# A change to a kernel

A Trainium2 kernel in raw Bass. Each change is traced through the code before it is run; then its result is given, and at the end why.

## The inputs

From the reference program:

~~~python
D_MODEL = 1024
BATCH = 1
SEQ = 1024
DEPTH = 1
DEC_BATCH = 8
DEC_SEQ = 16
PAST_LEN = 512
CHUNK = 64
N_META = 16
EPS = 1e-6
POOL_GROUPS = 4
POOL_WINDOWS = (2, 4, 8, 16)
POOL_GROUP_DIM = D_MODEL // POOL_GROUPS
POOL_WIDTH = POOL_GROUPS * POOL_GROUP_DIM
POOL_STATE = max(POOL_WINDOWS) - 1
N_HEADS = 8
N_KV_HEADS = 2
HEAD_DIM = D_MODEL // N_HEADS
KV_REP = N_HEADS // N_KV_HEADS
Q_WIDTH = N_HEADS * HEAD_DIM
KV_WIDTH = N_KV_HEADS * HEAD_DIM
N_IDX_HEADS = 4
IDX_DIM = 64
IDX_TOPK = 256
IDX_W_SCALE = (N_IDX_HEADS * IDX_DIM) ** -0.5
ATTN_SCALE = HEAD_DIM ** -0.5
QUERY_BLOCK = 128
ROPE_THETA = 500000.0
ROT_FRACTION = 4
IN_WIDTHS = (POOL_WIDTH, Q_WIDTH, KV_WIDTH, KV_WIDTH, N_IDX_HEADS * IDX_DIM, IDX_DIM, N_IDX_HEADS, D_MODEL, D_MODEL)
SPLIT_POINTS = tuple(int(s) for s in np.cumsum(IN_WIDTHS)[:-1])
IN_WIDTH = sum(IN_WIDTHS)
N_EXPERT_GROUPS = 4
EXPERTS_PER_GROUP = 8
N_EXPERTS = N_EXPERT_GROUPS * EXPERTS_PER_GROUP
EXPERT_TOPK = 2
def setup_inputs(seed: int = 0) -> dict:
    key = jax.random.key(seed)
    ks = jax.random.split(key, 22)
    def nrm(k, shape, scale=1.0):
        return jax.random.normal(k, shape, jnp.float32) * scale
    return {
        'x_prompt': nrm(ks[0], (BATCH, SEQ, D_MODEL)),
        'x_sample': nrm(ks[1], (DEC_BATCH, DEC_SEQ, D_MODEL)),
        'cache_k': nrm(ks[2], (DEPTH, DEC_BATCH, N_META + PAST_LEN, N_KV_HEADS, HEAD_DIM)),
        'cache_v': nrm(ks[3], (DEPTH, DEC_BATCH, N_META + PAST_LEN, N_KV_HEADS, HEAD_DIM)),
        'cache_idx_k': nrm(ks[4], (DEPTH, DEC_BATCH, N_META + PAST_LEN, IDX_DIM)),
        'state_pool': nrm(ks[5], (DEPTH, DEC_BATCH, POOL_STATE, POOL_WIDTH)),
        'meta_tokens': nrm(ks[6], (N_META, D_MODEL)),
        'norm_mix_g': 1.0 + nrm(ks[7], (DEPTH, D_MODEL), 0.01),
        'norm_ffn_g': 1.0 + nrm(ks[8], (DEPTH, D_MODEL), 0.01),
        'norm_final_g': 1.0 + nrm(ks[9], (D_MODEL,), 0.01),
        'w_in': nrm(ks[10], (DEPTH, D_MODEL, IN_WIDTH), D_MODEL ** -0.5),
        'w_pool': nrm(ks[11], (DEPTH, POOL_GROUPS, POOL_GROUP_DIM, POOL_GROUP_DIM), POOL_GROUP_DIM ** -0.5),
        'pool_scale': 1.0 + nrm(ks[12], (DEPTH, POOL_WIDTH), 0.01),
        'w_attn_out': nrm(ks[13], (DEPTH, Q_WIDTH, D_MODEL), Q_WIDTH ** -0.5),
        'w_out': nrm(ks[14], (DEPTH, D_MODEL, D_MODEL), D_MODEL ** -0.5),
        'w_router_group': nrm(ks[15], (DEPTH, D_MODEL, N_EXPERT_GROUPS), D_MODEL ** -0.5),
        'b_router_group': nrm(ks[16], (DEPTH, N_EXPERT_GROUPS), 0.01),
        'w_router_expert': nrm(ks[17], (DEPTH, D_MODEL, N_EXPERTS), D_MODEL ** -0.5),
        'b_router_expert': nrm(ks[18], (DEPTH, N_EXPERTS), 0.01),
        'w_expert_gate': nrm(ks[19], (DEPTH, N_EXPERTS, D_MODEL, D_EXPERT), D_MODEL ** -0.5),
        'w_expert_up': nrm(ks[20], (DEPTH, N_EXPERTS, D_MODEL, D_EXPERT), D_MODEL ** -0.5),
        'w_expert_down': nrm(ks[21], (DEPTH, N_EXPERTS, D_EXPERT, D_MODEL), D_EXPERT ** -0.5),
    }
def setup_inputs(seed=0):
    import zlib
    import numpy as np
    out = dict(_drawn_inputs(seed))
    spreads = {}
    factors = {}
    for name, (base, spread) in spreads.items():
        noise = np.random.default_rng([zlib.crc32(name.encode()), seed]).standard_normal(out[name].shape)
        drawn = base * np.exp(spread * noise) if base else spread * noise
        out[name] = jnp.asarray(drawn.astype(out[name].dtype))
    for name, factor in factors.items():
        out[name] = (out[name] * factor).astype(out[name].dtype)
    return out
~~~

## The kernel

This version passes the check below. Parts that the changes do not touch are left out, as marked.

~~~python
import math
from contextlib import ExitStack
import numpy as np
import concourse.bass as bass
from concourse import mybir
F32 = mybir.dt.float32
F32R = mybir.dt.float32r
BF16 = mybir.dt.bfloat16
I32 = mybir.dt.int32
U32 = mybir.dt.uint32
ALU = mybir.AluOpType
ACT = mybir.ActivationFunctionType
AX = mybir.AxisListType
P = 128
D = 1024
KD = D // P
META = 16
SEQ = 1024
DEC_B, DEC_S = 8, 16
PAST = 512
CHUNK = 64
NPT = SEQ // P
# ... lines 23 to 25 left out
SAMPLE0 = META + SEQ
EPS = 1e-6
HEADS, KVH, HD, REP = 8, 2, 128, 4
IH, ID = 4, 64
TOPK_P = 256
TOPK_S = (PAST + DEC_S) // 4
CACHE = META + PAST
SK = CACHE + DEC_S
# ... lines 34 to 55 left out
def build(nc, a):
    ctx = ExitStack()
    with ctx:
        def sb(name, shape, dt=F32):
            return ctx.enter_context(nc.sbuf_tensor(name, shape, dt))
        def sem(name):
            return ctx.enter_context(nc.semaphore(name))
# ... lines 63 to 98 left out
        RK = sb("region_kv", [P, 10240])
# ... lines 100 to 108 left out
        nbuf_t = sb("nbuf", [P, 1536])
# ... lines 110 to 161 left out
        def view(r, off, *dims):
            n = int(np.prod(dims))
            v = r[:, off:off + n]
            if len(dims) == 2:
                v = v.rearrange("p (a b) -> p a b", a=dims[0])
            if len(dims) == 3:
                v = v.rearrange("p (a b c) -> p a b c", a=dims[0], b=dims[1])
            return v
# ... lines 170 to 216 left out
        over_row = nbuf_t[:, 1504:1536].bitcast(I32)
# ... lines 218 to 232 left out
        qiB = view(RQ, 3088, IH, 640)
        kiC = view(RQ, 3088 + 2560, 4, SK)
        idxd = view(RQ, 7824, IH, 2, ID)
        NREL = 4
        rel = nbuf_t[:, :].rearrange("p (a b) -> p a b", a=NREL)
        vS = view(RK, 0, 10, 256)
        kT = view(RK, 2560, KVH, COLS)
        n_keys = [META + P * (i + 1) for i in range(NPT)]
        s_off = [4896 + sum(n_keys[:i]) for i in range(NPT)]
        sc = [RK[:, s_off[i]:s_off[i] + n_keys[i]] for i in range(NPT)]
        s_off_s = s_off[-1] + n_keys[-1]
        assert s_off_s + SK + 4 <= 10240
        sc_s = RK[:, s_off_s:s_off_s + SK + 4]
        qT = view(RQ, 0, HEADS, TOK)
        zT = view(RQ, 0, 2, COLS)
        wa = view(RQ, 2336, SAMPLE0)
        dT = view(RQ, 3376, 2, TOK)
        sg = view(RQ, 5680, 2, TOK)
        za, zb = view(RS, 0, DEC_B, 31), view(RS, 248, DEC_B, 31)
        nbuf = nbuf_t[:, :].rearrange("p (a b) -> p a b", a=6)
        nflat = nbuf_t[:, :]
        wpool = nflat[:, 0:1024].rearrange("p (g k d) -> p g k d", g=2, k=2)
        zs = nflat[:, 1024:1520].rearrange("p (a b c) -> p a b c", a=2, b=DEC_B)
        PB = [view(RT, 1520, REP, 1040), view(RT, 5680, REP, 1040)]
# ... lines 257 to 262 stand in the diff
        qsb = view(RH, 7376, 3, HEADS * DEC_S)
        wao_raw = [RK[:, 7168 - 3072 * q:7168 - 3072 * q + D].rearrange("p (k n) -> p k n", k=KD) for q in range(3)]
        mT = view(RH, 0, NT, KD, P)
        wout = view(RT, 0, KD, D)
        sB = view(RT, 8192, 2, TOK)
        mtmp = view(RT, 10496, 2, 384)
        x2 = view(RK, 0, NT, D)
        gffn = RK[:, 9216:10240]
        h2 = view(RT, 8192, 2, D)
        x2T = view(RT, 10240, KD, P)
# ... lines 273 to 282 left out
        hg = view(RT, 0, 3, D)
        hgT = view(RT, 3072, 2, KD, P)
        silu = view(RT, 5120, 2, P)
        actT = view(RT, 5376, 2, P)
        act_rows = view(RT, 10752, 2, P)
        ysb = view(RT, 5632, 3, D)
        y2 = [view(RW, 2048 * i, 2, D) for i in range(4)] + [view(RT, 8704, 2, D)] + [view(RQ, 2048 * i, 2, D) for i in range(4)]
# ... lines 290 to 324 left out
        f_flag = view(RT, 8192, OVER_J, NE)
        f_cum = view(RT, 8192 + NE * OVER_J, NE * OVER_J)
        f_one = view(RT, 8192 + 2 * NE * OVER_J, NE * OVER_J)
        f_junk = view(RT, 8192 + 3 * NE * OVER_J, NE * OVER_J)
        f_id = view(RT, 8192 + 4 * NE * OVER_J, 1)
        bank = [ctx.enter_context(nc.psum_tensor(f"bank{i}", [P, 512], F32)) for i in range(8)]
# ... lines 331 to 351 left out
        for n, (kind, b, c0, wd) in enumerate(PIECES):
# ... lines 353 to 359 left out
        IDX_KEYS = [[("ki", 0, tt)] + ([("qi", 0, tt)] if tt >= 2 else []) for tt in TILES["idx"]]
        ROPED = [key for keys in IDX_KEYS for key in keys]
        ROPED += [(kind, b, tt) for kind, b, _, _ in PIECES if kind in ("k", "q") for tt in TILES[kind]]
        RI = {key: i for i, key in enumerate(ROPED)}
        N_IDX = 18
        N_K = 28
        LOW_AT = {key: n for n, key in enumerate(key for key in ROPED[0:N_IDX] if key[2] < 9)}
        LAG = 3
        PER = 2
        RUN_Q = [(kind, b, tt) for kind, b, _, _ in PIECES if kind == "q" for tt in TILES[kind]]
        V_HEAD = 2
        def tcols(tt):
# ... lines 372 to 377 stand in the diff
            kind, b, tt = key
            if tt != TILES[kind][0]:
                return None
            return [n for n, pc in enumerate(PIECES) if pc[0:2] == (kind, b)][0]
        SCU = [(i, c, h) for i in range(1, NPT) for c in splits(n_keys[i], 384) for h in range(IH)]
        SCU += [(8, c, h) for c in splits(SK) for h in range(IH)]
        SC_PER_V = 9
        assert SC_PER_V * (10 - V_HEAD) >= len(SCU)
        PG = [("p", i, g) for i in reversed(range(NPT)) for g in range(KVH)]
# ... lines 387 to 395 left out
        def heads_of(x):
            return REP if x[0] == "p" else 1
        def chunks_of(x):
            return splits(n_keys[x[1]]) if x[0] == "p" else splits(SK)
        def trs_of(x):
            return x[1] + 2 if x[0] == "p" else 2
        U_AT = {x: sum(heads_of(y) for y in QO[:n]) for n, x in enumerate(QO)}
        S_AT = {x: sum(heads_of(y) * len(chunks_of(y)) for y in QO[:n]) for n, x in enumerate(QO)}
        T_AT = {x: sum(trs_of(y) for y in PO[:n]) for n, x in enumerate(PO)}
        O_AT = {x: n for n, x in enumerate(PO)}
        KEY_CHUNKS = splits(SAMPLE0)
# ... lines 407 to 410 left out
        def q_at(x):
            n = PG.index(x)
            return q_hi[n % 2] if n else q_hi_first, (slice(REP * x[2], REP * x[2] + REP), slice(x[1] * P, (x[1] + 1) * P)), n
        def slot_of(x):
            return (PG.index(x) if x[0] == "p" else x[1]) % 2
# ... lines 416 to 420 left out
        def probs_of(x, r):
            if x == PG[0]:
                return PB_FIRST[r]
            return PB[slot_of(x)][:, r, :] if x[0] == "p" else PBS[slot_of(x)]
# ... lines 425 to 435 left out
        def plan(st):
            nb = trs_of(PG[st]) if st >= 0 else 0
            todo = [(r, m) for r in range(REP) for m in range(len(chunks_of(PG[st + 1])))] if st + 1 < NPG else []
            out = []
            for j in range(nb):
                out.append([todo.pop(0) for _ in range(min(PER, len(todo)))])
            return nb, out, todo
# ... lines 443 to 467 left out
        pj_evac = sem("proj_evacuated")
        tr_done = sem("transposed")
# ... lines 470 to 486 left out
        u_done = sem("gated_pool_done")
        u_out = sems("gated_pool_out", 2)
        sb_out = sems("gate_b_out", 2)
        kb_in = sems("cache_in", 3)
        kb_new = sem("cache_new_keys")
        zero_ready = sem("zero_ready")
        qk_high = sem("queries_and_keys_high")
        qk_low = sem("queries_and_keys_rest")
        k_low1 = sem("second_keys_rest")
        a_s = sem("logits_done")
        a_sm = sem("logits_taken")
        a_max = sem("max_ready")
# ... lines 499 to 501 left out
        a_te = sem("probs_transposed_evacuated")
        a_o = sem("head_output_done")
# ... lines 504 to 569 left out
        def _(sp):
            def load_x(tt):
                c0, rows = tcols(tt)
# ... lines 573 to 581 left out
                sp.dma_start(stage(s if s < KD else s % 4, kk, wd),
                             w_v[:, kk * m:kk * (m + 1), c0:c0 + wd]).then_inc(staged(s)[0], 16)
            def load_piece(n):
                for m in range(W_STEPS[n]):
# ... lines 586 to 592 stand in the diff
                    sp.dma_start(dst, vS[0:rows, tt, :]).then_inc(v_out, 16)
                    return
                r = RI[key]
                sp.wait_ge(rope_done, r + 1)
# ... lines 597 to 620 left out
            def cache_in(b):
                if b >= 3:
                    sp.wait_ge(a_o, O_AT["s", b - 3, 0] + 1)
                s = b % 3
                v = vb[:, s, :].rearrange("p (j d) -> p j d", j=5)
# ... lines 626 to 629 left out
                sp.dma_start(v[16:32, 4, :], vS[16 * b:16 * b + 16, 9, :]).then_inc(kb_in[s], 16)
# ... lines 631 to 637 left out
            def load_x2(t):
                sp.dma_start(x2[:, t, :], a["xa"][META + P * t:META + P * (t + 1), :]).then_inc(tile_in[t], 16)
# ... lines 640 to 718 left out
        def _(pe):
            mm = nc.tensor.matmul
            def three(out, st_hi, st_lo, mv_hi, mv_lo, ready=None):
                for k in range(KD):
                    if ready is not None:
                        pe.wait_ge(ready, k + 1)
                    mm(out, st_hi(k), mv_hi(k), start=(k == 0), stop=False)
                    mm(out, st_hi(k), mv_lo(k), start=False, stop=False)
                    last = mm(out, st_lo(k), mv_hi(k), start=False, stop=(k == KD - 1))
                return last
            def bank_free(u):
                if u >= 4:
                    pe.wait_ge(pj_evac, u - 3)
                return bank[u % 4]
            def h_trans(tt):
                rows = tcols(tt)[1]
# ... lines 735 to 743 left out
            def proj_idx(tt):
                u = U["idx", 0, tt]
                o = 256 if tt == 0 else 0
                c0 = tcols(tt)[0]
                bk = bank_free(u)
                pe.wait_ge(h_ready, 2 * tt + 2)
                if tt == 0:
                    st_c = lambda t: t[:, :, c0:c0 + META]
                    out = bk[0:META, o:IDXW]
                else:
                    st_c = lambda t: t[:, :, c0:c0 + P]
                    out = bk[:, o:IDXW]
                three(out, lambda k: st_c(h_hi)[:, k, :], lambda k: st_c(h_lo)[:, k, :],
                      lambda k: w_ih[:, k, o:IDXW], lambda k: w_il[:, k, o:IDXW],
                      w_lo_done if tt == 0 else None).then_inc(pj_done, 1)
            def proj_nat(key):
                kind, b, tt = key
# ... lines 761 to 767 stand in the diff
            def trans(key):
                kind, b, tt = key
                if kind == "v":
                    return
                rows = tcols(tt)[1]
# ... lines 773 to 776 left out
                if r >= 2:
                    pe.wait_ge(tr_evac, r - 1)
                    if ROPED[r - 2] in LOW_AT:
                        pe.wait_ge(ix_low, LOW_AT[ROPED[r - 2]] + 1)
                bk = bank[4 + r % 2]
                src = nbuf[0:rows, r % 6, :]
                idn = ident[0:rows, 0:rows]
                if kind == "ki":
                    last = nc.tensor.transpose(bk[:, 0:rows], src[:, 0:P], idn)
                elif kind == "qi" and tt == 9:
                    for j in range(4):
                        last = nc.tensor.transpose(bk[:, j * P:(j + 1) * P],
                                                   idxd[:, j, :, :].rearrange("p u d -> p (u d)"), idn)
                else:
                    for j in range(2):
                        last = nc.tensor.transpose(bk[:, j * P:j * P + rows], src[:, j * P:(j + 1) * P], idn)
                last.then_inc(tr_done, 1)
# ... lines 794 to 802 left out
            def scores(s0, s1):
                for s in range(s0, min(s1, len(SCU))):
# ... lines 805 to 808 left out
                    if i < 8:
                        mm(b, qiS[i][:, h, :], ki_hi[:, c0:c1], start=True, stop=False)
                        last = mm(b, qiS[i][:, h, :], ki_lo[:, c0:c1], start=False, stop=True)
                    else:
                        for q in range(4):
                            last = mm(b, qiB[:, h, q * P:(q + 1) * P], kiC[:, q, c0:c1], start=(q == 0), stop=(q == 3))
# ... lines 815 to 844 left out
            for n, (kind, b, _, _) in enumerate(PIECES):
# ... lines 846 to 848 left out
                for cc in range(2):
                    for j, (c0, c1) in enumerate(COL3 if kind == "z" else TOK3):
                        o = 0 if kind == "z" else META
# ... lines 852 to 858 left out
            def qk(x, r, m):
# ... lines 860 to 865 left out
                elif n >= 3:
                    pe.wait_ge(a_sm, n - 2)
                b = logits_bank(x, n)
                if kind == "p":
                    qh, (_, ts_), nq = q_at(x)
                    out, lo = b[:, 0:c1 - c0], o_hi[:, REP * g + r, ts_]
# ... lines 872 to 876 left out
                    mm(out, qh[:, r, :], keys, start=True, stop=False)
                    if r == 0 and m == 0:
                        pe.wait_ge(qk_low, rest_at(nq))
                    mm(out, lo, keys, start=False, stop=False)
                    if nq < KVH and r == 0:
                        pe.wait_ge(*((qk_low, m + 2) if nq == 0 else (k_low1, m + 1)))
                    last = mm(out, qh[:, r, :], k_lo[:, g, c0:c1], start=False, stop=True)
                else:
# ... lines 885 to 888 left out
                    mm(b[:, 0:c1 - c0], repb[:, i, :], sbias[:, c0:c1], start=True, stop=False,
                       skip_group_check=True)
                    for gg in range(KVH):
                        q_b = qsb[:, i % 3, 64 * gg:64 * gg + 64]
                        last = mm(b[64 * gg:64 * gg + 64, 0:c1 - c0], q_b, kt[:, gg, c0:c1],
                                  start=False, stop=True, skip_group_check=True)
                last.then_inc(a_s, 1)
            def p_trans(x, j):
# ... lines 897 to 904 stand in the diff
                last.then_inc(a_t, 1)
            def p_values(x, j):
                g = x[2]
                nb = trs_of(x)
                t = T_AT[x] + j
# ... lines 910 to 920 stand in the diff
                    pe.wait_ge(a_p, U_AT[x] + 1)
                    pe.wait_ge(a_te, t - 1)
                    for j in range(4):
                        last = nc.tensor.transpose(bank[3 + t % 2][:, j * P:(j + 1) * P], pb[:, j * P:(j + 1) * P], ident)
                    last.then_inc(a_t, 1)
                else:
                    pe.wait_ge(a_te, t)
                    nc.tensor.transpose(bank[3 + (t + 1) % 2][0:32, 0:P], pb[:, 512:SK], ident).then_inc(a_t, 1)
            def s_values(x):
                i, t, ob = x[1], T_AT[x], bank[7]
                if i >= 1:
                    pe.wait_ge(a_oe, O_AT["s", i - 1, 0] + 1)
                pe.wait_ge(a_te, t + 2)
# ... lines 934 to 942 stand in the diff
            nat_run(RUN_Q, qk)
            pe.wait_ge(tr_evac, len(ROPED))
            pe.wait_ge(pj_evac, NU)
            pe.wait_ge(selected, NT)
            for st in STEPS[1:]:
                nb, during, after = plan(st)
                if st >= 0:
                    pe.wait_ge(a_p, U_AT[PG[st]] + REP)
                for j in range(nb):
                    p_trans(PG[st], j)
                    if j >= 2:
                        p_values(PG[st], j - 2)
                    for r, m in during[j]:
# ... lines 956 to 961 stand in the diff
                    p_values(PG[st], j)
                if st - 1 in S_STEP:
                    s_values(S_STEP[st - 1])
# ... lines 965 to 968 left out
            for c in range(KD):
                pe.wait_ge(wao_low, c + 1)
                for j, (c0, c1) in enumerate(TOK3):
# ... lines 972 to 975 left out
                    for k in range(KD):
                        hi, lo = wao_hi[c % 3][:, k, :], wao_lo[c % 3][:, k, :]
                        mm(out, hi, o_hi[:, k, c0:c1], start=(k == 0), stop=False, skip_group_check=True)
                        if c1 <= SEQ:
                            mm(out, hi, o_lo_p[:, k, c0:c1], start=False, stop=False, skip_group_check=True)
                        else:
                            mm(out[:, 0:SEQ - c0], hi, o_lo_p[:, k, c0:SEQ], start=False, stop=False, skip_group_check=True)
                            mm(out[:, SEQ - c0:c1 - c0], hi, o_lo_s[:, k, :], start=False, stop=False, skip_group_check=True)
                        last = mm(out, lo, o_hi[:, k, c0:c1], start=False, stop=(k == KD - 1), skip_group_check=True)
                    last.then_inc(b6_done, 1)
            def out_half(t, hf, k0, k1):
                u = 2 * t + hf
                bk, cs = bank[4 + hf][:, :], slice(hf * 512, (hf + 1) * 512)
                hi, lo = m_hi[t % 2], m_lo[t % 2]
                if k0 == 0 and u >= 2:
                    pe.wait_ge(x2_ready, u - 1)
                for k in range(k0, k1):
                    mm(bk, hi[:, k, :], w_out_hi[:, k, cs], start=(k == 0), stop=False, skip_group_check=True)
                    mm(bk, hi[:, k, :], w_out_lo[:, k, cs], start=False, stop=False, skip_group_check=True)
                    last = mm(bk, lo[:, k, :], w_out_hi[:, k, cs], start=False, stop=(k == KD - 1), skip_group_check=True)
                if k1 == KD:
                    last.then_inc(o7_done, 1)
            def out_half_first(hf):
                bk, cs = bank[4 + hf][:, :], slice(hf * 512, (hf + 1) * 512)
                for k in range(KD):
                    pe.wait_ge(wao_high, KD * (1 + hf) + k + 1)
                    mm(bk, m_hi[0][:, k, :], w_out_hi[:, k, cs], start=(k == 0), stop=False, skip_group_check=True)
                pe.wait_ge(m_low, 1)
                for k in range(KD):
                    mm(bk, m_lo[0][:, k, :], w_out_hi[:, k, cs], start=False, stop=False, skip_group_check=True)
                for k in range(KD):
                    pe.wait_ge(wao_low, KD * (1 + hf) + k + 1)
                    last = mm(bk, m_hi[0][:, k, :], w_out_lo[:, k, cs], start=False, stop=(k == KD - 1), skip_group_check=True)
# ... lines 1009 to 1018 left out
            def logits(t):
# ... lines 1020 to 1022 left out
                for k in range(KD):
                    last = mm(bank[t % 2][:, 0:NG + NE], x2T[:, k, :], wrout[:, k, :], start=(k == 0), stop=(k == KD - 1),
                              skip_group_check=True)
                last.then_inc(lg_done, 1)
            def rank(t):
                pe.wait_ge(hot_ready, t + 1)
                mm(bank[t % 2][:, 64:64 + NE], upper, a_bf[:, t, :], start=True, stop=False, skip_group_check=True)
                mm(bank[t % 2][:, 64:64 + NE], onesb, onehots[:, t, :], start=False, stop=True,
                   skip_group_check=True).then_inc(rank_done, 1)
# ... lines 1032 to 1056 left out
            mm(bank[2][:, 0:NE], onesb, onehots[:, NT, :], start=True, stop=True).then_inc(cnt_done, 1)
# ... lines 1058 to 1081 left out
            def gate_up_split(e):
# ... lines 1083 to 1094 left out
                for k in range(KD):
                    last = mm(out, rowsT_lo[:, par, k, :], high[:, :, k, :], start=False, stop=(k == KD - 1),
                              skip_group_check=True)
# ... lines 1098 to 1133 left out
            for i in range(FILL):
                mm(bank[7][:, :], ident, consts[:, 0:512], start=True, stop=True)
            for t in range(1, NT, 2):
                pe.wait_ge(tile_in[t], tile_seen[t] + 32)
                for hf in range(2):
                    b, cs = bank[t - 1 + hf][:, :], slice(hf * 512, (hf + 1) * 512)
                    mm(b, ident, y2[t][:, 0, cs], start=True, stop=False)
                    mm(b, ident, y2[t][:, 1, cs], start=False, stop=False)
                    mm(b, ident, x2[:, t, cs], start=False, stop=True).then_inc(y1_pe, 1)
        @block.scalar
        def _(act):
            cp = nc.scalar.copy
            act.dma_start(consts[:, :], a["consts"]).then_inc(const_in, 16)
            act.dma_start(gmix, a["gmix"]).then_inc(g1_in, 16)
            def square1(tt):
                rows = tcols(tt)[1]
# ... lines 1150 to 1154 left out
            def h_upper(tt):
                c0, rows = tcols(tt)
                for hf in range(2):
                    act.wait_ge(hT_done, 2 * tt + hf + 1)
                    cp(h_hi[:, 4 * hf:4 * hf + 4, c0:c0 + rows],
                       bank[6 + hf][:, :].rearrange("p (k t) -> p k t", k=4)[:, :, 0:rows]).then_inc(h_high, 1)
            def split_hi(n, m0=0, m1=None):
# ... lines 1162 to 1165 left out
                for m in range(m0, W_STEPS[n] if m1 is None else m1):
                    s = W_AT[n] + m
                    act.wait_ge(*staged(s))
                    cp(w_hi(n)[:, kk * m:kk * (m + 1), :], stage(s if s < KD else s % 4, kk, wd)).then_inc(w_hi_done, 1)
            def evac_nat(key):
                kind, b, tt = key
                rows = tcols(tt)[1]
# ... lines 1173 to 1179 stand in the diff
            def nbuf_free(r):
                if r >= 6:
                    act.wait_ge(tr_done, r - 5)
                    if out_count(r % 6, r):
                        act.wait_ge(nat_out[r % 6], out_count(r % 6, r))
            def evac_idx(tt):
                rows = tcols(tt)[1]
                u = U["idx", 0, tt]
                act.wait_ge(pj_done, u + 1)
                bk = bank[u % 4]
                for kind, b, _ in IDX_KEYS[tt]:
                    r = RI[kind, b, tt]
                    nbuf_free(r)
                    if kind == "ki":
                        cp(nbuf[0:rows, r % 6, 0:ID], bk[0:rows, 256:256 + ID])
                    else:
                        cp(nbuf[0:rows, r % 6, :], bk[0:rows, 0:256])
                nc.scalar.mul(wis[0:rows, tt, :], bk[0:rows, 256 + ID:IDXW], IDX_SCALE).then_inc(pj_evac, 1)
            def evac_tr(key):
# ... lines 1199 to 1201 left out
                c0, rows = tcols(tt)
                r = RI[key]
                act.wait_ge(tr_done, r + 1)
                bk = bank[4 + r % 2]
                if kind == "ki" and tt < 9:
                    cp(ki_hi[:, c0:c0 + rows], bk[:, 0:rows]).then_inc(tr_evac, 1)
                elif kind == "ki":
                    act.wait_ge(kic_in, 16)
                    for u in range(2):
                        src = bk[64 * u:64 * u + 64, 0:P].rearrange("p (q x) -> p q x", x=32)
                        last = cp(kiC[64 * u:64 * u + 64, :, CACHE:SK], src[:, :, 16 * u:16 * u + 16])
                    last.then_inc(tr_evac, 1)
                elif kind == "qi" and tt < 9:
                    for u in range(2):
                        rows_u = slice(ID * u, ID * u + ID)
                        last = cp(qiS[tt - 1][rows_u, u::2, :],
                                  bk[rows_u, 0:256].rearrange("p (j t) -> p j t", j=2))
                    last.then_inc(tr_evac, 1)
                elif kind == "qi":
                    act.wait_ge(qib_zero, 1)
                    for u in range(2):
                        dst = qiB[64 * u:64 * u + 64, :, :].rearrange("p h (q x) -> p h q x", x=160)
                        src = bk[64 * u:64 * u + 64, :].rearrange("p (h q x) -> p h q x", h=4, x=32)
                        for h in range(IH):
                            last = cp(dst[:, h, :, 16 * u:16 * u + 16], src[:, h, :, 16 * u:16 * u + 16])
                    last.then_inc(tr_evac, 1)
                elif kind == "k":
                    src = bk[:, 0:256].rearrange("p (g t) -> p g t", g=2)
                    cp(kT[:, :, c0:c0 + rows], src[:, :, 0:rows]).then_inc(tr_evac, 1)
                else:
                    cp(qT[:, 2 * b:2 * b + 2, c0 - META:c0 - META + P],
                       bk[:, 0:256].rearrange("p (j t) -> p j t", j=2)).then_inc(tr_evac, 1)
# ... lines 1234 to 1283 left out
            def pool_evac(g):
                for cc in range(2):
                    c = 2 * g + cc
                    act.wait_ge(pool_out[cc], 32 * (g + 1))
                    for j, (c0, c1) in enumerate(TOK3):
                        u = U["pool", g, (cc, j)]
                        act.wait_ge(pj_done, u + 1)
                        nc.scalar.mul(zT[:, cc, c0:c1], bank[u % 4][:, 0:384], pscale[:, c:c + 1]).then_inc(pj_evac, 1)
            for n, (kind, b, _, _) in enumerate(PIECES):
# ... lines 1293 to 1295 left out
                for cc in range(2):
# ... lines 1297 to 1300 left out
                    elif kind == "ga" and b >= 1:
                        act.wait_ge(u_done, c - 1)
                    elif kind == "gb":
# ... lines 1304 to 1307 left out
                    for j, (c0, c1) in enumerate(COL3 if kind == "z" else TOK3):
                        u = U[kind, b, (cc, j)]
                        act.wait_ge(pj_done, u + 1)
                        if kind == "z":
                            cp(zT[:, cc, c0:c1], bank[u % 4][:, 0:c1 - c0]).then_inc(pj_evac, 1)
                        else:
                            nc.scalar.activation(sg[:, cc, c0:c1], bank[u % 4][:, 0:384], ACT.Sigmoid).then_inc(pj_evac, 1)
                    if kind == "gb":
                        act.wait_ge(pj_evac, u + 1)
# ... lines 1317 to 1326 left out
                p = probs_of(x, r)[:, 0:chunks_of(x)[-1][1]]
                nc.scalar.activation(p, p, ACT.Exp, bias=stat(x, r, "neg"), scale=ATTN_SCALE,
                                     accum_out=stat(x, r, "sum")).then_inc(a_exp, 1)
            def tevac(x, j):
# ... lines 1331 to 1338 stand in the diff
                else:
                    cp(PT[0:32, t % 3, 0:P], bank[3 + t % 2][0:32, 0:P]).then_inc(a_te, 1)
            def wao_upper(c):
                if c >= 3:
                    act.wait_ge(b6_done, 3 * (c - 2))
                act.wait_ge(wao_in[c % 3], 16 * (c // 3 + 1))
                cp(wao_hi[c % 3][:, :, :], wao_raw[c % 3]).then_inc(wao_high, 1)
            def q_upper(x):
                qh, (hs, ts_), n = q_at(x)
                if n >= 2:
                    act.wait_ge(a_s, S_AT[PG[n - 2]] + REP * len(chunks_of(PG[n - 2])))
                cp(qh[:, :, :], qT[:, hs, ts_]).then_inc(qk_high, 1)
            def first_group_steps(i):
                if i == 29:
# ... lines 1353 to 1356 left out
                    for m, (c0, c1) in enumerate(KEY_CHUNKS):
                        cp(k_hi_first[m][:, :], kT[:, 0, c0:c1]).then_inc(qk_high, 1)
                if i in (33, 34, 36, 37):
                    expo(PG[0], (33, 34, 36, 37).index(i))
                if i == 36:
                    act.wait_ge(pj_done, NU)
                    for c0, c1 in KEY_CHUNKS:
                        cp(k_hi[:, 1, c0:c1], kT[:, 1, c0:c1]).then_inc(qk_high, 1)
# ... lines 1365 to 1368 left out
            act.wait_ge(tr_evac, len(ROPED))
            for st in STEPS[1:]:
                if st == 10:
                    wao_upper(0)
                nb, during, after = plan(st)
                ends = [[r for r, m in q if m == len(chunks_of(PG[st + 1])) - 1] for q in during]
                for j in range(nb):
                    if j == max(nb - 3, 1) and st + 2 < NPG:
                        q_upper(PG[st + 2])
                    tevac(PG[st], j)
                    if st == 0 and j == 3:
                        for m, (c0, c1) in enumerate(KEY_CHUNKS):
                            cp(k_hi[:, 0, c0:c1], k_hi_first[m][:, :]).then_inc(qk_high, 1)
# ... lines 1382 to 1384 left out
                for r in (ends[nb - 1] if nb else []):
# ... lines 1386 to 1401 left out
            def x2t(t, hf):
# ... lines 1403 to 1405 left out
                cp(x2T[:, 4 * hf:4 * hf + 4, :], bank[6 + hf][:, :].rearrange("p (k t) -> p k t", k=4)).then_inc(t7_evac, 1)
# ... lines 1407 to 1411 left out
            def merged_upper(t):
                if t >= 2:
                    act.wait_ge(o7_done, 2 * t - 2)
                cp(m_hi[t % 2][:, :, :], mT[:, t, :, :]).then_inc(m_high, 1)
            def wout_upper(hf):
                for k in range(KD):
                    cp(w_out_hi[:, k, hf * 512:(hf + 1) * 512], wout[:, k, hf * 512:(hf + 1) * 512]).then_inc(wao_high, 1)
# ... lines 1419 to 1447 left out
            def expert_upper(e):
# ... lines 1449 to 1451 left out
                cp(e_high[e % 2][:, 0, :, :], e_gate(e % NSLOT)).then_inc(wao_high, 1)
                cp(e_high[e % 2][:, 1, :, :], e_up(e % NSLOT)).then_inc(wao_high, 1)
# ... lines 1454 to 1471 left out
            for e in range(NE):
# ... lines 1473 to 1483 left out
                cp(actT[:, e % 2, :], bank[6 + e % 2][:, 2 * P:3 * P]).then_inc(actT_ready, 1)
# ... lines 1485 to 1497 left out
            for t in range(NT):
                if t % 2 == 0:
                    act.wait_ge(y1_done, t // 2 + 1)
                else:
                    for hf in range(2):
                        act.wait_ge(y1_pe, t + hf)
                        cp(x2[:, t, hf * 512:(hf + 1) * 512], bank[t - 1 + hf][:, :]).then_inc(sum_out, 1)
# ... lines 1505 to 1510 left out
        def _(dve):
# ... lines 1512 to 1515 left out
            def link(ins):
                dve_n[0] += 1
                ins.then_inc(dve_c, 1)
                dve.wait_ge(dve_c, dve_n[0])
# ... lines 1520 to 1540 left out
            def index_rest(tt_):
                for key in IDX_KEYS[tt_]:
                    c0, rows = tcols(tt_)
                    bk = bank[4 + RI[key] % 2]
# ... lines 1545 to 1604 left out
            def bias_of(i):
                if i == 8:
                    ts(sbias[:, :], sc_s[:, 0:SK], BETWEEN, NEG_BIAS, ALU.is_gt, ALU.mult).then_inc(selected, 1)
                    return
                link(ts(sc[i], sc[i], BETWEEN, NEG_BIAS, ALU.is_gt, ALU.mult))
                nc.vector.memset(sc[i][0:64, n_keys[i] - CHUNK:n_keys[i]], NEG_BIAS).then_inc(selected, 1)
            link(nc.vector.memset(sc[0], 0.0))
            nc.vector.memset(sc[0][0:64, n_keys[0] - CHUNK:n_keys[0]], NEG_BIAS).then_inc(selected, 1)
# ... lines 1613 to 1621 left out
            def ttr(x, r):
# ... lines 1623 to 1625 left out
                if r == 0 and before(x):
                    dve.wait_ge(a_t, T_AT[before(x)] + trs_of(before(x)))
# ... lines 1628 to 1635 left out
                if len(ch) > 1:
                    link(nc.vector.tensor_reduce(stat(x, r, "max"), stat(x, r, "max3")[:, 0:len(ch)], AX.X, ALU.max))
                    src = stat(x, r, "max")
                else:
                    src = stat(x, r, "max3")[:, 0:1]
                ts(stat(x, r, "neg"), src, -ATTN_SCALE, None, ALU.mult).then_inc(a_max, 1)
# ... lines 1642 to 1646 left out
            def oevac(x):
                kind, i, g = x
                dve.wait_ge(a_o, O_AT[x] + 1)
                if kind == "p":
                    hs, t0, t1 = slice(REP * g, REP * g + REP), i * P, (i + 1) * P
                    src = bank[5 + slot_of(x)][:, :].rearrange("p (r t) -> p r t", r=REP)
                    lo = o_lo_p[:, hs, t0:t1]
                else:
                    hs, t0, t1 = slice(0, HEADS), SEQ + 16 * i, SEQ + 16 * i + 16
                    src = bank[7][:, 0:P].rearrange("p (r t) -> p r t", r=HEADS)
                    lo = o_lo_s[:, :, 16 * i:16 * i + 16]
                hi = o_hi[:, hs, t0:t1]
                link(nc.vector.tensor_copy(hi, src))
                tt(lo, src, hi.bitcast(F32), ALU.subtract).then_inc(a_oe, 1)
# ... lines 1661 to 1670 left out
                tt(k_lo[:, 0, c0:c1], kT[:, 0, c0:c1], k_hi_first[m][:, :].bitcast(F32), ALU.subtract).then_inc(qk_low, 1)
            for r in range(REP):
                ttr(PG[0], r)
                if r >= 1:
# ... lines 1675 to 1682 stand in the diff
                    for r in range(REP):
                        ttr(PG[st + 1], r)
                        if r >= 1:
                            scale(PG[st + 1], r - 1)
                        elif st - 1 in S_STEP:
                            scale(S_STEP[st - 1], 0)
                    scale(PG[st + 1], REP - 1)
# ... lines 1690 to 1866 left out
        def _(pool):
            tt = nc.gpsimd.tensor_tensor
            pool_n = [0]
            def link(ins):
                pool_n[0] += 1
                ins.then_inc(pool_c, 1)
                pool.wait_ge(pool_c, pool_n[0])
# ... lines 1874 to 1882 left out
            def rope(key):
# ... lines 1884 to 1895 left out
                pool.wait_ge(pj_evac, U["idx", 0, ti] + 1 if kind in ("ki", "qi") else U[key] + 1)
# ... lines 1897 to 1907 left out
                if kind == "qi" and ti == 9:
                    link(last)
                    src = nbuf[:, r % 6, :].rearrange("p (h d) -> p h d", h=IH)
# ... lines 1911 to 1922 left out
            def rstd1(t):
                pool.wait_ge(ms1_ready, t + 1)
                rstd(tnrm, t, tcols(t)[1]).then_inc(rstd1_ready, 1)
# ... lines 1926 to 1951 left out
            pool.wait_ge(tr_done, N_K)
# ... lines 1953 to 1961 left out
            def windows(g, cc):
                zi = 2 * g + cc
                pool.wait_ge(pj_evac, U["z", g, (cc, 2)] + 1)
# ... lines 1965 to 1970 left out
                for lv in range(g + 1):
# ... lines 1972 to 1974 left out
                    tt(nxt[:, lo:SAMPLE0], cur[:, lo:SAMPLE0], cur[:, lo - sh:SAMPLE0 - sh], ALU.add)
# ... lines 1976 to 1979 left out
                nc.gpsimd.tensor_scalar(cur[:, META:SAMPLE0], cur[:, META:SAMPLE0], inv, None, ALU.mult)
                link(nc.gpsimd.tensor_scalar(cur_s[:, :, 15:31], cur_s[:, :, 15:31], inv, None, ALU.mult))
                tt(dT[:, cc, 0:SEQ], cur[:, META:SAMPLE0], z[:, META:SAMPLE0], ALU.subtract)
                tt(dst_s, cur_s[:, :, 15:31], z_s[:, :, 15:31], ALU.subtract).then_inc(win_done, 1)
                pool.wait_ge(win_done, zi + 1)
                pool.dma_start(a["o_poolT"][zi * P:(zi + 1) * P, :],
                               z[:, SAMPLE0 - POOL_STATE:SAMPLE0]).then_inc(pool_out[cc], 16)
                pool.dma_start(a["o_poolsT"][:, zi * P:(zi + 1) * P, :].rearrange("b p s -> p b s"),
                               z_s[:, :, 16:31]).then_inc(pool_out[cc], 16)
            def gate_mult(g):
                for cc in range(2):
                    c = 2 * g + cc
                    pool.wait_ge(pj_evac, U["pool", g, (cc, 2)] + 1)
# ... lines 1993 to 2014 left out
            def new_keys(b):
                kt = kTb[:, b % 3, :].rearrange("p (g n) -> p g n", g=KVH)
                if b >= 3:
                    pool.wait_ge(a_o, O_AT["s", b - 3, 0] + 1)
                else:
                    pool.wait_ge(pj_done, NU)
                    pool.wait_ge(tr_evac, len(ROPED))
                nc.gpsimd.tensor_copy(qsb[:, b % 3, :].rearrange("p (h t) -> p h t", h=HEADS),
                                      qT[:, :, SEQ + 16 * b:SEQ + 16 * b + 16])
                nc.gpsimd.tensor_copy(kt[:, :, CACHE:SK],
# ... lines 2025 to 2030 stand in the diff
            for b in range(3):
                new_keys(b)
            for b in range(3, DEC_B):
# ... lines 2034 to 2053 left out
            def scatter(src, idx, s):
                pool.indirect_dma_start(out=y_d, out_offset=bass.IndirectOffsetOnAxis(ap=idx, axis=0), in_=src,
# ... lines 2056 to 2073 left out
            with pool.If(n_over > 0):
                pool.wait_ge(dn_done, NE)
                with pool.Fori(0, n_over) as it:
# ... lines 2077 to 2079 left out
                    for o, src in ((0, a["wg"]), (1024, a["wu"])):
                        pool.dma_start(eslot[0][:, o:o + 1024], src[bass.ds(ex, 1), :, :].rearrange("o p c -> p (o c)")).then_inc(ov_w, 16)
# ... lines 2082 to 2115 left out
    one = 0x3F80
# ... lines 2117 to 2174 left out
~~~

## The check

Each version is built for the chip and then run in the instruction-level simulator with its race detector on. The run must end, and the outputs must be finite and agree with the reference within bounds. A version can fail by a data race, a semaphore race, a deadlock, NaN or inf, wrong values, a read of memory that it has not written, or a refusal by the build. The simulator fills memory that was never written with NaN and refuses most reads of bytes that still belong to an earlier tile. The race detector takes semaphore waits and drains, with what follows from them, as order. Queue order serves between TensorE's matmuls and transposes, except in the row-tile case below; on another engine it does not order a compute instruction's write after an earlier compute instruction's read, whatever the distance. It also counts as data races, when nothing orders them, two engines on one PSUM bank and 32-partition quadrant, reads included; two matmuls from different row tiles of one tiling mode into one bank and quadrant; and two Pool instructions in which different Q7 cores both read or both write the same 16 partitions, the cores being counted from each operand's start partition. A wait on an engine's compute instruction covers its earlier compute instructions. Most reads of SBUF or PSUM bytes last written under another tensor's name are refused, padding included.

## Change 1, to the kernel above

~~~diff
--- before.py
+++ after.py
@@ -257,6 +257,7 @@
         PB_FIRST = [RW[:, 4096 + 1040 * r:4096 + 1040 * (r + 1)] for r in range(3)] + [RW[:, 0:1040]]
         PT = view(RT, 9840, 3, 512)
         PBS = [nbuf_t[:, 0:SK], nbuf_t[:, SK:2 * SK]]
+        PTC = view(nbuf_t, 2 * SK, REP, CHUNK)
         kTb = view(RH, 0, 3, KVH * SK)
         vb = view(RH, 3 * KVH * SK, 3, 5 * 256)
         zero = RH[:, 7104:7104 + 272]
@@ -372,6 +373,16 @@
             if tt == 0:
                 return 0, META
             return META + P * (tt - 1), P
+        V_FIRST = META + CHUNK
+        def vcols(j):
+            if j == 9:
+                return SAMPLE0, P
+            c0 = V_FIRST + P * (j - 1) if j else 0
+            return c0, V_FIRST if j == 0 else min(P, SAMPLE0 - c0)
+        def key_tile(x, j):
+            if j == trs_of(x) - 1:
+                return n_keys[x[1]] - CHUNK, CHUNK
+            return vcols(j)
         def out_count(s, r):
             return 16 * len([i for i in range(r) if i % 6 == s and ROPED[i][0] in ("ki", "k")])
         def first_tile(key):
@@ -586,7 +597,7 @@
                     load_step(n, m)
             def rows_out(key):
                 kind, b, tt = key
-                c0, rows = tcols(tt)
+                c0, rows = vcols(tt) if kind == "v" else tcols(tt)
                 if kind == "v":
                     sp.wait_ge(pj_evac, U[key] + 1)
                     dst = a["o_v"][c0:c0 + rows, :] if tt < 9 else a["o_vs"]
@@ -761,7 +772,7 @@
                 n = [i for i, pc in enumerate(PIECES) if pc[0:2] == (kind, b)][0]
                 if first_tile(key) is not None:
                     pe.wait_ge(w_lo_done, W_AT[n + 1])
-                c0 = tcols(tt)[0]
+                c0 = vcols(tt)[0] if kind == "v" else tcols(tt)[0]
                 u = U[key]
                 three(bank_free(u)[:, 0:256], lambda k: h_hi[:, k, c0:c0 + P], lambda k: h_lo[:, k, c0:c0 + P],
                       lambda k: w_hi(n)[:, k, :], lambda k: w_lo(n)[:, k, :]).then_inc(pj_done, 1)
@@ -897,8 +908,7 @@
                 t = T_AT[x] + j
                 if t >= 2:
                     pe.wait_ge(a_te, t - 1)
-                rows = META if j == 0 else P
-                k0 = 0 if j == 0 else META + P * (j - 1)
+                k0, rows = key_tile(x, j)
                 for r in range(REP):
                     last = nc.tensor.transpose(bank[3 + t % 2][0:rows, r * P:(r + 1) * P],
                                                probs_of(x, r)[:, k0:k0 + rows], ident)
@@ -910,11 +920,13 @@
                 pe.wait_ge(a_te, t + 1)
                 if j == 0 and before(x):
                     pe.wait_ge(a_oe, O_AT[before(x)] + 1)
-                rows = META if j == 0 else P
-                last = mm(bank[5 + slot_of(x)][:, :], vS[0:rows, j, g * HD:(g + 1) * HD], PT[0:rows, t % 3, :],
-                          start=(j == 0), stop=(j == nb - 1))
+                out, values = bank[5 + slot_of(x)], vS[:, j, g * HD:(g + 1) * HD]
                 if j == nb - 1:
-                    last.then_inc(a_o, 1)
+                    mm(out[:, :].rearrange("p (r t) -> p r t", r=REP)[:, :, CHUNK:P], values, PTC,
+                       start=False, stop=True, skip_group_check=True).then_inc(a_o, 1)
+                else:
+                    rows = key_tile(x, j)[1]
+                    mm(out[:, :], values[0:rows, :], PT[0:rows, t % 3, :], start=(j == 0), stop=False, skip_group_check=True)
             def s_trans(x, part):
                 pb, t = probs_of(x, 0), T_AT[x]
                 if part == 0:
@@ -934,9 +946,8 @@
                 v = vb[:, i % 3, :].rearrange("p (j d) -> p j d", j=5)
                 for gg in range(KVH):
                     for j in range(5):
-                        rows = P if j < 4 else 32
-                        src = PT[0:rows, t % 3, j * P:(j + 1) * P] if j < 4 else PT[0:rows, (t + 1) % 3, 0:P]
-                        last = mm(ob[:, 64 * gg:64 * gg + 64], v[0:rows, j, gg * HD:(gg + 1) * HD],
+                        src = PT[:, t % 3, j * P:(j + 1) * P] if j < 4 else PT[:, (t + 1) % 3, 0:P]
+                        last = mm(ob[:, 64 * gg:64 * gg + 64], v[:, j, gg * HD:(gg + 1) * HD],
                                   src[:, 64 * gg:64 * gg + 64], start=(j == 0), stop=(j == 4),
                                   skip_group_check=True)
                 last.then_inc(a_o, 1)
@@ -956,6 +967,7 @@
                         qk(PG[st + 1], r, m)
                 for r, m in after:
                     qk(PG[st + 1], r, m)
+                pe.wait_ge(zero_ready, 2)
                 for j in range(max(nb - 2, 0), nb):
                     if st - 1 in S_STEP:
                         s_trans(S_STEP[st - 1], j - (nb - 2))
@@ -1173,7 +1185,7 @@
                 act.wait_ge(pj_done, U[key] + 1)
                 bk = bank[U[key] % 4]
                 if kind == "v":
-                    cp(vS[0:rows, tt, :], bk[0:rows, 0:256]).then_inc(pj_evac, 1)
+                    cp(vS[:, tt, :], bk[:, 0:256]).then_inc(pj_evac, 1)
                     return
                 nbuf_free(RI[key])
                 cp(nbuf[0:rows, RI[key] % 6, :], bk[0:rows, 0:256]).then_inc(pj_evac, 1)
@@ -1331,8 +1343,11 @@
                 kind = x[0]
                 t = T_AT[x] + j
                 act.wait_ge(a_t, t + 1)
-                if kind == "p":
-                    rows = META if j == 0 else P
+                if kind == "p" and j == trs_of(x) - 1:
+                    late = bank[3 + t % 2][0:CHUNK, :].rearrange("p (r t) -> p r t", r=REP)[:, :, CHUNK:P]
+                    cp(PTC[0:CHUNK, :, :], late).then_inc(a_te, 1)
+                elif kind == "p":
+                    rows = key_tile(x, j)[1]
                     cp(PT[0:rows, t % 3, :], bank[3 + t % 2][0:rows, :]).then_inc(a_te, 1)
                 elif j == 0:
                     cp(PT[:, t % 3, :], bank[3 + t % 2][:, :]).then_inc(a_te, 1)
@@ -1675,8 +1690,10 @@
                     scale(PG[0], r - 1)
             scale(PG[0], REP - 1)
             dve.wait_ge(pj_done, NU)
+            dve.wait_ge(tr_done, len(ROPED))
             nc.vector.memset(zero, 0.0).then_inc(zero_ready, 1)
-            dve.wait_ge(zero_ready, 1)
+            nc.vector.memset(PTC[CHUNK:P, :, :], 0.0).then_inc(zero_ready, 1)
+            dve.wait_ge(zero_ready, 2)
             q_rest(PG[1])
             for st in STEPS[1:]:
                 if st + 1 < NPG:
@@ -2025,6 +2042,9 @@
                                       kT[:, :, SAMPLE0 + 16 * b:SAMPLE0 + 16 * b + 16]).then_inc(kb_new, 1)
             pool.wait_ge(pj_done, NU)
             pool.wait_ge(tr_evac, len(ROPED))
+            last_keys = vb.rearrange("p s (j d) -> p s j d", j=5)[:, :, 4, :]
+            for p0, p1 in ((32, 64), (64, P)):
+                link(nc.gpsimd.memset(last_keys[p0:p1, :, :], 0.0))
             for m, (c0, c1) in enumerate(KEY_CHUNKS):
                 pool.wait_ge(qk_high, 3 + m + 2)
                 tt(k_lo[:, 1, c0:c1], kT[:, 1, c0:c1], k_hi[:, 1, c0:c1].bitcast(F32), ALU.subtract).then_inc(k_low1, 1)
~~~

### Trace

1. Hunks in order.
 - `PTC`: `nbuf_t` columns 1088..1343, shape [128, 4, 64].
 - `vcols` and `key_tile`: new tiling of keys and values.
 - `rows_out`, `proj_nat`: value tiles use `vcols`.
 - `p_trans`: rows and offsets from `key_tile`, banks 3 and 4.
 - `p_values`: the last tile reads `PTC` and writes half the columns of bank 5 or 6.
 - `s_values`: contraction over all 128 rows for j = 4.
 - PE loop: a wait on `zero_ready` 2.
 - `evac_nat`: copies all 128 rows of a value tile.
 - `tevac`: the last tile goes to `PTC[0:CHUNK]`.
 - DVE: a wait on `tr_done`, a second memset, `zero_ready` now reaches 2.
 - Pool: two linked memsets in `vb` rows 32..127.

2. Do the tiles still cover the keys? `V_FIRST` = 80. Tile 0 is 0..79, tile 1 is 80..207, tile 4 is 464..591, tile 8 is 976..1039 (64 rows), tile 9 is the sample. For i = 7, `n_keys` = 1040 and `trs_of` = 9, so j = 8 gives (976, 64), equal to `vcols(8)`'s start. For i = 3, `n_keys` = 528, j = 4 gives (464, 64), again `vcols(4)`'s start. For i = 0, j = 0 is 0..79 and j = 1 is 80..143. Nothing is missed or doubled.

3. `proj_nat` reads `h_hi[:, k, c0:c0 + P]`. Tile 8 reads columns 976..1103, inside 1168 columns if `COLS` covers the sample tile, as tile 9's 1040..1167 requires. Value tiles now straddle two h tiles. Are both ready? `proj_idx` makes PE wait `h_ready, 2 * tt + 2` per tile, and index scores for tiles 1 to 7 and the sample are interleaved with the value tiles from `V_HEAD` on (`SC_PER_V * (10 - V_HEAD)`), so the index projections likely precede values. The exact run order is in left-out lines.

4. `cp(vS[:, tt, :], bk[:, 0:256])` reads 128 bank rows. The matmul has 128 stationary columns, so all 128 rows are written, even for tiles 0 and 8. Row 64 onward of tile 8 holds finite sample values. The store takes only `vS[0:rows, tt, :]`: 80 rows to 0..79, 64 rows to 976..1039. The `v_out` increments stay one per tile.

5. Is dropping the early 64 queries from the last tile exact? The bias writes `NEG_BIAS` into `sc[i][0:64, n_keys[i] - CHUNK:n_keys[i]]`, after the selection, and for `sc[0]` likewise. Those are partitions 0..63 (queries) and exactly the last 64 keys, so their probabilities were vanishing contributions. The last matmul adds only to columns 64..127 of each head, and `late` takes the same ones. The values agree.

6. PSUM accumulation. For j = 0, `start=True` over 512 columns clears and sets the bits of the whole bank; middle tiles add; the last adds to a strided 4 × 64 subset, which the Trainium skill's PSUM page describes as element by element behaviour where bits are set. Columns 0..63 of each head never see `stop=True`. That page says the last-matmul flag has no observable effect, and `skip_group_check=True` is on every one of these matmuls. `a_o` rises once, on the last matmul, after the others in PE order, so `oevac` reads complete sums. Out, moving and stationary shapes are [128, 4, 64], [128, 4, 64] and [128, 128].

7. Who wrote `PTC` before its first read? Rows 0..63: ACT in `tevac`, then `a_te`; PE waits `a_te, t + 1`. Rows 64..127: DVE memset, and PE waits `zero_ready, 2` before the tail loop. Could the last tile be reached earlier? Inside the loop only `p_values(PG[st], j - 2)` runs, at most nb - 3. The last, nb - 1, is after the wait. The padding rows of `vS` are finite by step 4, so 0 times them is 0.

8. Does `PTC` collide in `nbuf_t`? `PBS` ends at 1088, where `PTC` begins; `over_row` starts at 1504. Rope slots 4 and 5 (1024..1535) are the earlier users. DVE waits `tr_done, len(ROPED)`, so every transpose that read a slot is complete, and Pool's rope and ACT's evacuation came before those. Key stores from these slots are behind `nbuf_free`'s `nat_out` wait, with 4 × 8 or more q tiles following. `zs`, `wpool` and `rel` occupy the same bytes before the q run overwrites them. ACT's own first write follows `a_t` of attention transposes, later in PE order than all rope transposes.

9. `PTC` has one buffer. Can ACT overwrite it while PE reads? ACT waits `a_t, t + 1` from the next group's last transpose, issued after the previous group's last `p_values`; a wait on PE covers its earlier instructions. Closed. For `PT`, transposition t is still issued after values t - 3: for s part 0, where nb is 3 or more, t - 3 is j = nb - 3, issued in the main loop; for part 1 it is nb - 2, issued just before.

10. `zero_ready` takes two increments from DVE memsets in FIFO order. Does the extra `tr_done` wait deadlock? PE issues all rope transposes in the q run, which precedes `STEPS[1:]`; they wait on `tr_evac` and rope, not on these memsets. PE's `zero_ready` wait follows the `a_p` wait on earlier work. DVE first needs `a_s` for group 0 and `pj_done` NU, both from PE work already issued. No cycle.

11. `s_values` now reads `PT[:, (t + 1) % 3, 0:P]` where `tevac` wrote only 0..31. Are rows 32..127 ever written? Group 0 has nine tiles: t = 1 fills slot 1, t = 2 slot 2, t = 3 slot 0, all 128 rows. Samples come later, so stale rows are finite, and ACT's earlier writes are covered by the later `a_te` wait (t + 2). The `vb` rows are zeroed by Pool at 32..63 and 64..127, legal starts, in all three slots. `new_keys` and `cache_in`'s printed line touch rows 16..31 or other bytes; CACHE = 528 leaves rows 0..15 for the cache part, whose lines are left out.

12. Is that memset ordered before PE's read? `link` waits for it, then Pool issues the `k_low1` subtractions; PE waits `k_low1, m + 1` in `qk` for group 1, before any sample values. Against earlier h reads in `RH`, Pool waits `pj_done, NU`. Ordered both ways.

13. Row tiles: j = 0 is now K = 80 rather than 16, and the last and s matmuls are K = 128, so all span the full rows; no smaller row tile mixes into banks 5 to 7. Transposes contract over 128 and write 80, 128 or 64 partitions from 0.

14. Forecast: no fault found. The riskiest new access is the 128-row read of `PTC`, closed by `pe.wait_ge(zero_ready, 2)`; next is the stale `PT` rows in `s_values`, closed by group 0's full writes and the zeroed `vb` rows. The residual risk lies in left-out ordering lines. The version should pass.

Verdict before the run: it passes the check (chance of passing: 82 in 100).

### Result

The version passed the check. It also gave the right result on a Trainium2 chip.

## Why change 1 passed

A near version failed with a data race:

~~~text
RaceCondition: Serialization hazard (Pool instruction with Q7 core 0 writing SBUF partitions 32-47 then Pool instruction with Q7 core 2 writing SBUF partitions 32-47): the earlier instruction is Pool instruction #621 and engine Pool is only synchronized with Pool instructions through #620 when the current instruction issues; two Q7 cores both reading, or both writing, the same 16 SBUF partitions at the same time can corrupt data and hang the Pool engine (seen on trn2 hardware). Make the Pool engine wait for the earlier instruction's completion before it issues the current one.
Earlier instruction:
[cut]
~~~

From that version to this one:

~~~diff
--- before.py
+++ after.py
@@ -502,5 +502,4 @@
         kb_new = sem("cache_new_keys")
         zero_ready = sem("zero_ready")
-        tail_zero = sem("cache_tail_zero")
         qk_high = sem("queries_and_keys_high")
         qk_low = sem("queries_and_keys_rest")
@@ -944,6 +943,4 @@
                 if i >= 1:
                     pe.wait_ge(a_oe, O_AT["s", i - 1, 0] + 1)
-                else:
-                    pe.wait_ge(tail_zero, 2)
                 pe.wait_ge(a_te, t + 2)
                 v = vb[:, i % 3, :].rearrange("p (j d) -> p j d", j=5)
@@ -2048,5 +2045,5 @@
             last_keys = vb.rearrange("p s (j d) -> p s j d", j=5)[:, :, 4, :]
             for p0, p1 in ((32, 64), (64, P)):
-                nc.gpsimd.memset(last_keys[p0:p1, :, :], 0.0).then_inc(tail_zero, 1)
+                link(nc.gpsimd.memset(last_keys[p0:p1, :, :], 0.0))
             for m, (c0, c1) in enumerate(KEY_CHUNKS):
                 pool.wait_ge(qk_high, 3 + m + 2)
~~~

The most fragile place is the Pool memset pair on `last_keys[p0:p1, :, :]`, which starts at partitions 32 and 64, followed by `tt(k_lo[:, 1, c0:c1], ...)`, which starts at partition 0.

The deciding rule comes from the message: Pool must wait for the earlier instruction when two Q7 cores both write the same 16 partitions. Cores are counted from the operand's start, so in the 32..63 memset core 0 writes 32-47. In an operand from partition 0, core 2 writes them. The GPSIMD page adds that consecutive Pool instructions are no barrier between cores.

The near version gave each memset only `.then_inc(tail_zero, 1)`, with PE as the waiter, so Pool itself never waited. The race was reported on Pool #621, with Pool synchronized through #620. The cut message does not name the pair: #621 is likely the 32..63 memset, and the later one likely the first `k_lo` subtraction.

Here `link(...)` increments `pool_c` and makes Pool wait after each memset. It also replaces the removed PE wait on `tail_zero`: both memsets finish before any `k_low1` increment, and PE waits `k_low1, m + 1` in `qk` for the second group before any `s_values`.

The trace in hindsight. The forecast was right. Step 12 found that `link` followed by the `k_low1` wait orders the zeroing before PE's read. It compared these writes only with PE's reads; no step compared Q7 cores, and step 11 stopped at "legal starts".

Step 8 is false in "`zs`, `wpool` and `rel` occupy the same bytes": `wpool` is columns 0:1024 and `PTC` begins at 1088. Step 10's "all rope transposes in the q run" is too wide: `RUN_Q` holds only q tiles, and the index and key transposes lie outside it; its conclusion stands, since PE waits `tr_evac, len(ROPED)` before `STEPS[1:]`. Step 13's "all span the full rows" is loose, since j = 0 contracts 80 of 128. Its "write 80, 128 or 64 partitions" is false: it omits the sample's second transpose, which writes `[0:32, 0:P]`.

Steps 3 and 11 said they met left-out lines; step 12's "h reads in `RH`" is a placement not printed. The pass settles those doubts for the simulator, and the chip gave the right result.

To carry over. When a change adds Pool writes starting at a partition other than 0, count the Q7 cores from that start and check that Pool itself waits before a neighbouring Pool instruction writes the same partitions with other cores. A semaphore that only another engine waits on does not give that order, unless Pool then waits for something that follows from that engine's wait.
